# A change to a kernel

A Trainium2 kernel in Tile. Each change is traced through the code before it is run; then its result is given, and at the end why.

## The inputs

From the reference program:

~~~python
D_MODEL = 1024
BATCH = 1
SEQ = 1024
DEPTH = 1
DEC_BATCH = 8
DEC_SEQ = 8
PAST_LEN = 4096
PAGE_SIZE = 128
N_HEADS = 8
N_KV_HEADS = 2
HEAD_DIM = 64
GQA_GROUP = N_HEADS // N_KV_HEADS
IDX_HEADS = 8
IDX_DIM = 64
TOPK_MAX = 256
Q_BLOCK = 128
GLA_HEADS = 4
GLA_DK_TOT = D_MODEL // 2
GLA_DV_TOT = D_MODEL
GLA_DK = GLA_DK_TOT // GLA_HEADS
GLA_DV = GLA_DV_TOT // GLA_HEADS
GATE_RANK = 16
GATE_TAU = 16.0
GLA_CHUNK = 64
D_FF = 4 * D_MODEL
NORM_EPS = 1e-5
DN_ALPHA = (2 * DEPTH) ** 0.25
DN_BETA = (8 * DEPTH) ** -0.25
PROJ_SPLITS = (
    ('q_a', N_HEADS * HEAD_DIM),
    ('k_a', N_KV_HEADS * HEAD_DIM),
    ('v_a', N_KV_HEADS * HEAD_DIM),
    ('q_i', IDX_HEADS * IDX_DIM),
    ('k_i', IDX_DIM),
    ('w_i', IDX_HEADS),
    ('q_b', GLA_DK_TOT),
    ('k_b', GLA_DK_TOT),
    ('v_b', GLA_DV_TOT),
    ('g_b', GLA_DV_TOT),
    ('a_b', GATE_RANK),
    ('gate_a', D_MODEL),
    ('gate_b', D_MODEL),
)
kernel_name = 'dsa_gla_gated_hybrid_step'
def setup_inputs(seed: int = 0) -> dict:
    key = jax.random.key(seed)
    ks = jax.random.split(key, 24)
    f32 = jnp.float32
    n_pages = PAST_LEN // PAGE_SIZE
    used = DEC_BATCH * n_pages
    n_pool = used + max(1, used // 4)
    def nrm(k, shape, scale):
        return jax.random.normal(k, shape, f32) * scale
    page_table = jax.random.permutation(ks[0], n_pool)[:used].reshape(DEC_BATCH, n_pages).astype(jnp.int32)
    return {
        'x_prompt': nrm(ks[1], (BATCH, SEQ, D_MODEL), 1.0),
        'x_sample': nrm(ks[2], (DEC_BATCH, DEC_SEQ, D_MODEL), 1.0),
        'cache_k': nrm(ks[3], (DEPTH, n_pool, PAGE_SIZE, N_KV_HEADS, HEAD_DIM), 1.0),
        'cache_v': nrm(ks[4], (DEPTH, n_pool, PAGE_SIZE, N_KV_HEADS, HEAD_DIM), 1.0),
        'cache_kidx': nrm(ks[5], (DEPTH, n_pool, PAGE_SIZE, IDX_DIM), 1.0),
        'state_gla': nrm(ks[6], (DEPTH, DEC_BATCH, GLA_HEADS, GLA_DK, GLA_DV), 0.5),
        'page_table': page_table,
        'w_in': nrm(ks[7], (DEPTH, D_MODEL, D_IN), D_MODEL ** -0.5),
        'w_alpha2': nrm(ks[8], (DEPTH, GATE_RANK, GLA_DK_TOT), GATE_RANK ** -0.5),
        'b_alpha': nrm(ks[9], (DEPTH, GLA_DK_TOT), 0.1),
        'gla_norm_g': 1.0 + nrm(ks[10], (DEPTH, GLA_DV), 0.02),
        'w_attn_o': nrm(ks[11], (DEPTH, N_HEADS * HEAD_DIM, D_MODEL), (N_HEADS * HEAD_DIM) ** -0.5),
        'w_gla_o': nrm(ks[12], (DEPTH, GLA_DV_TOT, D_MODEL), GLA_DV_TOT ** -0.5),
        'w_out': nrm(ks[13], (DEPTH, D_MODEL, D_MODEL), DN_BETA * D_MODEL ** -0.5),
        'ln1_g': 1.0 + nrm(ks[14], (DEPTH, D_MODEL), 0.02),
        'ln1_b': nrm(ks[15], (DEPTH, D_MODEL), 0.02),
        'w_ff1': nrm(ks[16], (DEPTH, D_MODEL, D_FF), D_MODEL ** -0.5),
        'w_ff2': nrm(ks[17], (DEPTH, D_FF, D_MODEL), DN_BETA * D_FF ** -0.5),
        'ln2_g': 1.0 + nrm(ks[18], (DEPTH, D_MODEL), 0.02),
        'ln2_b': nrm(ks[19], (DEPTH, D_MODEL), 0.02),
    }
def setup_inputs(seed=0):
    import zlib
    import numpy as np
    out = dict(_drawn_inputs(seed))
    spreads = {}
    factors = {'gla_norm_g': 25.03,
     'ln1_g': 2.757,
     'ln1_b': 2.762,
     'ln2_g': 8.436,
     'ln2_b': 8.232,
     'cache_k': 3.815,
     'cache_v': 2.992,
     'cache_kidx': 3.147}
    for name, (base, spread) in spreads.items():
        noise = np.random.default_rng([zlib.crc32(name.encode()), seed]).standard_normal(out[name].shape)
        drawn = base * np.exp(spread * noise) if base else spread * noise
        out[name] = __import__('jax').numpy.asarray(drawn.astype(out[name].dtype))
    for name, factor in factors.items():
        out[name] = (out[name] * factor).astype(out[name].dtype)
    return out
~~~

## The kernel

This version passes the check below. Parts that the changes do not touch are left out, as marked.

~~~python
from collections import deque
from contextlib import ExitStack
import numpy as np
import concourse.bacc as bacc
import concourse.bass as bass
import concourse.tile as tile
from concourse import bass_utils, mybir
from concourse._compat import with_exitstack
from concourse.masks import make_identity
F32 = mybir.dt.float32
F32R = mybir.dt.float32r
BF = mybir.dt.bfloat16
# ... lines 13 to 15 left out
OP = mybir.AluOpType
# ... lines 17 to 19 left out
P = 128
TP = 1024
TS = 64
T = TP + TS
KT = 8
NB = 8
PAST = 4096
KEYS = PAST + TS
HALF = 2048
SW = HALF + TS
# ... lines 30 to 35 stand in the diff
NPG = 34
QIS = 4
NPX = 8
NBP = 32
NBS = 6
NRW = 6
# ... lines 42 to 55 left out
NAHL = 4
# ... lines 57 to 78 left out
def f32(ap):
    return ap.bitcast(F32)
def view(ap, offset, dims):
    return bass.AP(tensor=ap.tensor, offset=ap.offset + offset, ap=[list(d) for d in dims])
class Counted(Exception):
    pass
class Clock:
# ... lines 86 to 93 left out
        self.after = {}
# ... lines 95 to 99 left out
    def take(self, tile, name, tag, bufs):
        k = (name, self.seen.get((name, None), 0))
# ... lines 102 to 105 left out
        if self.uses:
            free = self.free.setdefault(tag, [0.0] * bufs)
            self.left[n] = (self.uses.get(k, 0), tag)
# ... lines 109 to 111 left out
            else:
                t = self.t["pe"] + 3.0
                self.owed[tag] = self.owed.get(tag, 0) + 1
                self.short.append((tag, name))
            self.after[n] = t
        return tile
    def drop(self, n):
        k = self.key.get(n)
# ... lines 120 to 122 left out
        if n in self.left:
# ... lines 124 to 126 left out
            else:
                del self.left[n]
                if self.owed.get(tag, 0):
                    self.owed[tag] -= 1
                else:
                    self.free[tag].append(self.used[n])
    @staticmethod
    def span(ap):
# ... lines 135 to 138 left out
        lo = ap.offset % max(d[0][0], 1)
        return name, lo, lo + 1 + sum((c - 1) * abs(s) for s, c in list(d)[1:])
    def ready(self, ap):
        name, lo, hi = self.span(ap)
        return max((t for a, b, t in self.written.get(name, ()) if a < hi and b > lo), default=0.0)
    def bank(self, tile):
        name = tile.tensor.name
        self.psum.add(name)
        free = [i for i in range(8) if self.banks[i] is None or self.banks[i] not in self.pinned]
        i = min(free, key=lambda i: self.used.get(self.banks[i], 0.0))
        self.after[name] = self.used.get(self.banks[i], 0.0)
        self.banks[i] = name
    def cost(self, e, op, outs, ins):
# ... lines 152 to 157 left out
        if e == "dve":
            return 0.069 + n * {"reciprocal": 0.00625, "tensor_tensor_scan": 0.0021}.get(op, 0.00104) + 0.06 * (aps > 3)
# ... lines 160 to 177 left out
    def note(self, e, op, a, k):
        ap = [x for x in a if isinstance(x, bass.AP)]
        outs = [k[n] for n in ("out", "accum_out") if isinstance(k.get(n), bass.AP)]
        ins = [x for n, x in k.items() if n not in ("out", "accum_out") and isinstance(x, bass.AP)]
        if isinstance(k.get("out"), bass.AP):
# ... lines 183 to 189 left out
        start = max([self.t[e]] + [self.ready(x) for x in ins] + [self.after.get(x.tensor.name, 0.0) for x in outs])
        held = e in self.shared and self.locks(e, op, outs, ins)
        if held:
            for lo, hi in self.shared["pool" if e == "dve" else "dve"]:
                if lo <= start < hi:
                    start = hi
        if e == "act" and "dma" not in op:
            f = {AF.Ln: 1, AF.Sqrt: 2, AF.Exp: 0, AF.Tanh: 0}.get(a[2] if len(a) > 2 else k.get("func"), self.table)
# ... lines 198 to 201 left out
        if held:
            self.shared[e].append((start, end))
        if "dma" in op:
            x = outs[0]
            n = x.size() if callable(x.size) else x.size
            self.ring[e] = max(self.ring.get(e, 0.0), end + 0.6) + 4 * n / 360e3
            if e == "sp":
                self.fly.append(self.ring[e])
            end = self.ring[e] + DMAL
        lag = LAGS.get(e, LAG) + (POOLLAG * (end - start) if e == "pool" and "dma" not in op else 0.0)
        for x in ins + outs:
            name = x.tensor.name
            self.used[name] = max(self.used.get(name, 0.0), end + lag)
        for x in outs:
            name, lo, hi = self.span(x)
            w = [r for r in self.written.get(name, ()) if not (lo <= r[0] and r[1] <= hi)]
            self.written[name] = w + [(lo, hi, end + lag)]
        for x in ins + outs:
            self.drop(x.tensor.name)
class Engine:
    def __init__(self, clock, raw, name):
        self.clock, self.raw, self.name = clock, raw, name
    def __getattr__(self, op):
        f = getattr(self.raw, op)
# ... lines 226 to 230 left out
class Stream:
# ... lines 232 to 240 left out
    def step(self):
# ... lines 242 to 249 left out
        elif y:
            self.need = y
class Order:
# ... lines 253 to 255 left out
    def add(self, gen, engines=("dve", "act"), slack=2.0, margin=None, at=None):
# ... lines 257 to 259 left out
    def run(self, until):
        c = self.clock
        while not all(s.done for s in list(until)):
            now = c.t["pe"]
            best = None
            for s in self.streams:
                w = s.when()
                if w is None:
                    continue
# ... lines 269 to 280 left out
def hybrid_step(ctx, tc, A, O, uses):
# ... lines 282 to 284 left out
    pe, dve, act, pool, sp = eng
    psum = ctx.enter_context(tc.tile_pool(name="psum", bufs=8, space=PSUM))
    dram = ctx.enter_context(tc.tile_pool(name="dram", bufs=1, space=DRAM))
# ... lines 288 to 294 left out
    at_s = [dram.tile([512, 2, 384], F32R, name=f"at_s{c}") for c in range(3)]
    ga_s = [dram.tile([2, P, T], F32, name=f"ga_s{f}") for f in range(8)]
    mk_s = dram.tile([P, 2 * T], BF, name="mk_s")
    def bank(name, pin=False):
        t = psum.tile([P, 512], F32, name=name, tag="bank", bufs=8)
        clock.bank(t)
        if pin:
            clock.pinned.add(t.tensor.name)
        return t
# ... lines 304 to 307 left out
    def xpage(name, dt=F32, shape=(P, 2, 384)):
# ... lines 309 to 312 left out
    env = locals()
    with ExitStack() as ph:
        front(ph, tc, env, A, O)
    with ExitStack() as ph:
        back(ph, tc, env, A, O)
# ... lines 318 to 321 left out
def front(ph, tc, env, A, O):
    nc = tc.nc
    clock = env["clock"]
    pe, dve, act, pool, sp = env["eng"]
    bank, unpin, const, idf = env["bank"], env["unpin"], env["const"], env["idf"]
    qa_s, ka_s, va_s, ob_s, at_s, ga_s = (env[n] for n in ("qa_s", "ka_s", "va_s", "ob_s", "at_s", "ga_s"))
    pgs = ph.enter_context(tc.tile_pool(name="pgs", bufs=1))
    env["deep"] = 1 << 30
    env["alone"] = ()
    gpool = ph.enter_context(tc.tile_pool(name="csg", bufs=1))
    phase = ph.enter_context(ExitStack())
    cs = [phase.enter_context(tc.tile_pool(name="csa", bufs=1, reuse_waits="tile"))]
    order = Order(clock)
    def page(name, dt=F32, shape=None):
        return clock.take(pgs.tile(shape or [P, T], dt, name=name, tag="pg", bufs=NPG), name, "pg", NPG)
# ... lines 337 to 359 left out
    sp.dma_start(ptab, view(A["page_table"], 0, [[0, P], [32, 8], [1, 32]]))
# ... lines 361 to 364 left out
    def w_load(i):
        src, kt, m = jobs[i][0]
        pages = []
        for k0 in range(0, kt, 1024 // m):
            kn = min(1024 // m, kt - k0)
            r = page(f"wr{i}_{k0}", F32, [P, kn, m])
            sp.dma_start(r, src[:, k0:k0 + kn, :])
            pages.append([r, None, kn])
        wt[i] = pages
    def w_split(i):
        for n, e in enumerate(wt[i]):
# ... lines 376 to 382 left out
    def w_get(i):
        while state["split"] <= min(i + (i not in env["alone"]), len(jobs) - 1):
            while state["dma"] <= min(state["split"] + (1 if i < env["deep"] else 2), len(jobs) - 1):
# ... lines 386 to 403 left out
    for c, (c0, n) in enumerate(CH):
# ... lines 405 to 442 left out
    raw = {}
# ... lines 444 to 446 left out
        raw[n] = l = page(f"kir{qq}{p}", F32R, [P, 1024])
        sp.dma_start(f32(l.rearrange("p (g k) -> p g k", g=8)),
                     view(ci_s[p // 2], (p % 2 * 64 + qq * 16) * 8192, [[P, P], [16384, 8], [1, P]]))
    for c, (c0, n) in enumerate(CH):
# ... lines 451 to 525 left out
    def fmajor(w, c, name):
        c0, n = CH[c]
        ps = bank(name, True)
# ... lines 529 to 535 left out
    def to_stacks(ps, c, st):
        c0, n = CH[c]
# ... lines 538 to 545 left out
    def qi_job(f):
        def run(w):
            st = [page(f"qi{2 * f + e}", F32R) for e in range(2)]
# ... lines 549 to 554 left out
    def misc_job(w):
        for c in range(3):
            c0, n = CH[c]
# ... lines 558 to 575 left out
    def qa_job(f):
        def run(w):
            st = [page(f"qa{2 * f + e}", F32R) for e in range(2)]
# ... lines 579 to 629 left out
    def idx_sample():
# ... lines 631 to 668 left out
        def sums(p, r, n, po, first, last):
# ... lines 670 to 712 left out
    def ka_job(w):
        st = [page(f"ka{i}", F32R) for i in range(4)]
        for c in range(3):
            c0, n = CH[c]
# ... lines 717 to 736 left out
    def va_job(w):
        vf[0] = page("vf")
        for c in range(3):
            c0, n = CH[c]
# ... lines 741 to 743 left out
        order.add(va_tail(vf.pop(0)), at=0)
# ... lines 745 to 764 left out
        def __init__(self, name, tiles, sign=0):
# ... lines 766 to 831 left out
        for qt in (0, 1):
# ... lines 833 to 835 left out
    def top_sample():
# ... lines 837 to 857 left out
        lo, hi, nx = g.m, gt_, gc
        dve.tensor_scalar(hi, g.u, 31, -1, op0=OP.arith_shift_right, op1=OP.bitwise_xor)
        dve.scalar_tensor_tensor(g.u, hi, 0x7fffffff, g.u, op0=OP.bitwise_and, op1=OP.bitwise_xor)
        dve.tensor_scalar(lo, g.u, 0xffff, None, op0=OP.bitwise_and)
        dve.tensor_scalar(lo, lo, 1.0, None, op0=OP.add)
        dve.tensor_scalar(hi, lo, 16, None, op0=OP.arith_shift_right)
        dve.tensor_scalar(nx, g.u, 16, None, op0=OP.arith_shift_right)
        dve.tensor_tensor(hi, hi, nx, op=OP.add)
        dve.tensor_scalar(hi, hi, 16, None, op0=OP.logical_shift_left)
        dve.tensor_scalar(lo, lo, 0xffff, None, op0=OP.bitwise_and)
        dve.tensor_tensor(nx, hi, lo, op=OP.bitwise_or)
# ... lines 869 to 876 left out
        ps = pairs(prt[:, 0:2])
# ... lines 878 to 894 left out
        ps = pairs(prt[:, 0:2])
# ... lines 896 to 921 left out
        sp.dma_start(env["mk_s"][:, :SW], mk["s"][:, :SW])
    G = [dict() for _ in range(4)]
    def qkb_job(h, key, scale):
        def run(w):
            t = page(f"g{key}{h}")
            for c in range(3):
                c0, n = CH[c]
                ps = yield from fmajor(w, c, f"{key}b{h}_{c}")
                act.activation(t[:, c0:c0 + n], ps[:, :n], AF.Copy, scale=scale)
            G[h][key] = t
        return run
    def vb_job(h):
        def run(w):
            v = [page(f"gv{h}{i}", F32, [P, 4, 256]) for i in range(2)] + [csg(f"gvs{h % 2}", [P, 256])]
            for t0 in range(0, 9, 2):
                ps = bank("psv", True)
                for t in range(t0, min(t0 + 2, 9)):
                    m = P if t < 8 else TS
# ... lines 940 to 944 left out
                else:
                    act.activation(v[2][:TS], ps[:TS, :256], AF.Copy)
            G[h]["v"] = v
        return run
    def gla_pre(h):
# ... lines 950 to 953 left out
        for c in range(3):
            c0, n = CH[c]
            s = slice(c0, c0 + n)
# ... lines 957 to 986 left out
    def gla(h):
# ... lines 988 to 993 left out
        ps = bank("psas")
        pe.matmul(ps[:TS, :TS], k[:, TP:T], q[:, TP:T], start=True, stop=True)
        pe.transpose(ps[:TS, P:2 * P], k[:, TP:T], idf)
        ats = csg("ats", [TS, TS])
        dve.tensor_tensor(ats, ps[:TS, :TS], bde, op=OP.mult)
        kts = csg("kts", [TS, P])
        act.activation(kts, ps[:TS, P:2 * P], AF.Copy)
        qz = small("gqz", 512).rearrange("p (a b) -> p a b", b=TS)
        pool.tensor_tensor(qz, q[:, None, TP:T].to_broadcast([P, 8, TS]), bcol, op=OP.mult)
        st = {}
        def half(i):
            st[i] = page(f"gst{i}", F32, [P, 4, 256])
            sp.dma_start(st[i], A["state"][4 * i:4 * i + 4, h].rearrange("b k v -> k b v"))
        half(0)
        def sample():
            po = bank("pos", True)
            dve.memset(ssq[64:128, 8:9], 1.0)
            yield [ats, vs[:TS]]
            pe.matmul(po[:TS, :256], ats, vs[:TS], start=True, stop=False)
            for i in range(2):
                kz = small("gkz", 512).rearrange("p (a b) -> p a b", b=P)
                pool.tensor_tensor(kz[:TS], kts[:, None, :].to_broadcast([TS, 4, P]),
                                   brow[:, 4 * i:4 * i + 4, None].to_broadcast([TS, 4, P]), op=OP.mult)
                yield [st[i], qz]
                for b in range(4):
                    pe.matmul(po[:TS, :256], qz[:, 4 * i + b, :], st[i][:, b, :], start=False, stop=i == 1 and b == 3)
                if i == 0:
                    half(1)
                for j in range(2):
                    yield [kz]
                    pu = bank("pus")
                    for x in range(2):
                        pe.matmul(pu[:, x * 256:(x + 1) * 256], kz[:TS, 2 * j + x, :], vs[:TS], start=True, stop=True)
                    for x in range(2):
# ... lines 1028 to 1031 left out
                        dve.scalar_tensor_tensor(st[i][:, b, :], st[i][:, b, :], la, u, op0=OP.mult, op1=OP.add)
                sp.dma_start(O["gla_s"][4 * i:4 * i + 4, h].rearrange("b k v -> k b v"), st[i])
            unpin(po)
            yield [po]
            act.activation(vs[:TS], po[:TS, :256], AF.Square, accum_out=ssq[:TS, 8:9])
            act.activation(vs[:TS], po[:TS, :256], AF.Copy)
# ... lines 1038 to 1055 left out
        at, kt = yield from quads(0)
# ... lines 1057 to 1102 left out
        for ci in range(9):
            v = (va, vb)[ci // 4][:, ci % 4, :] if ci < 8 else vs[:TS]
            m = P if ci < 8 else TS
# ... lines 1106 to 1109 left out
    def g_job(h, j):
        def run(w):
# ... lines 1112 to 1114 left out
            for c in range(3):
                c0, n = CH[c]
# ... lines 1117 to 1120 left out
                for tt in range(c0 // P, (c0 + n + P - 1) // P):
                    x0 = tt * P - c0
                    if tt < 8:
                        pe.transpose(po[:, x0:x0 + P], o[tt // 4][:, tt % 4, js], idf)
                    else:
                        pe.transpose(po[:, x0:x0 + TS], o[2][:TS, js], idf[:TS, :TS])
                dve.scalar_tensor_tensor(t[:, :n], t[:, :n], 1.0, pg[:, :n], op0=OP.add, op1=OP.mult)
                dve.scalar_tensor_tensor(t[:, :n], po[:, :n], gn5[:, j:j + 1], t[:, :n], op0=OP.mult, op1=OP.mult)
                sp.dma_start(ob_s[2 * h + j][:, c0:c0 + n], t[:, :n])
        return run
    def gate_job(f, i):
        def run(w):
            t = page(f"gate{i}{f}")
            for c in range(3):
                c0, n = CH[c]
                ps = yield from fmajor(w, c, f"gate{i}{f}_{c}")
                act.activation(t[:, c0:c0 + n], ps[:, :n], AF.Tanh, scale=0.5)
            sp.dma_start(ga_s[f][i], t)
        return run
    units = [(qt, 2 * g + hp) for g in range(2) for qt in range(7, -1, -1) for hp in range(2)]
# ... lines 1141 to 1143 left out
    def loadq(i):
        if i < len(units):
            qt, hp = units[i]
            qs[i] = clock.take(cs[0].tile([P, 2, P], F32R, name=f"qq{qt}{hp}", tag="qq", bufs=3), f"qq{qt}{hp}", "qq", 3)
            sp.dma_start(f32(qs[i]), f32(qa_s[2 * hp:2 * hp + 2, :, qt * P:(qt + 1) * P].rearrange("h p q -> p h q")))
# ... lines 1149 to 1156 left out
    def at_load():
        yield lambda: s_gl.done and s_tp.done and state["job"] >= mark["start"]
        phase.close()
        cs[0] = ph.enter_context(tc.tile_pool(name="csb", bufs=1, reuse_waits="tile"))
# ... lines 1161 to 1163 left out
    def at_soft():
# ... lines 1165 to 1168 left out
        def norm(x):
# ... lines 1170 to 1172 left out
            done.append((x[0], x[1], x[2]))
            if len(done) == 2:
                soft.append((x[0], [d[2] for d in done]))
# ... lines 1176 to 1178 left out
        for i, (qt, hp) in enumerate(units):
            yield lambda: len(soft) < 2
            loadq(i + 2)
            q = qs.pop(i)
            g = hp // 2
# ... lines 1184 to 1186 left out
            w = (qt + 1) * P
# ... lines 1188 to 1190 left out
            for h in range(2):
                p = pair[:, h] if w <= 512 else page("pp", F32, [P, TP])
                mx = tiny("mx", 4)
                for j in range(nk):
                    k0 = j * 512
                    n = min(512, w - k0)
                    yield [q, ka[0], ka[1]]
                    ps = bank("psq")
                    pe.matmul(ps[:, :n], q[:, h], ka[0][:, k0:k0 + n], start=True, stop=False)
                    pe.matmul(ps[:, :n], q[:, h], ka[1][:, k0:k0 + n], start=False, stop=True)
                    dve.tensor_tensor_reduce(out=p[:, k0:k0 + n], in0=ps[:, :n], in1=mk[qt][:, k0:k0 + n], scale=1.0, scalar=NEG,
# ... lines 1202 to 1205 left out
                fly.append(((qt, hp), h, p, mx))
# ... lines 1207 to 1218 left out
    def at_pv():
        tails = deque()
        def tail(qt, hp, po):
# ... lines 1222 to 1226 left out
            unpin(po)
            yield [o[:64]]
            hl = clock.take(cs[0].tile([P, 256], F32R, name="ahl", tag="ahl", bufs=NAHL), "ahl", "ahl", NAHL)
# ... lines 1230 to 1239 stand in the diff
                if tails[0][1] is None:
                    tails.popleft()
        for _ in units:
            yield lambda: len(soft) > 0
            (qt, hp), pd = soft[0]
            vp = kv["v", hp // 2]
            po = bank("pov", True)[:, :256]
            pend = deque()
            def flush(kt, m, hl, last):
                for j in range(m):
                    for e in range(2):
                        pe.matmul(po, vp[:, kt + j], hl[:, e, 256 * j:256 * j + 256],
                                  start=kt + j + e == 0, stop=last and j == m - 1 and e == 1)
            for kt in range(0, qt + 1, 2):
                yield pd
                m = min(2, qt + 1 - kt)
# ... lines 1256 to 1259 left out
                hl = page("phl", F32R, [P, 2, 512])
                act.activation(hl[:, 0, :256 * m], pt, AF.Copy)
                dve.tensor_sub(hl[:, 1, :256 * m], pt, f32(hl[:, 0, :256 * m]))
                pend.append((kt, m, hl))
# ... lines 1264 to 1275 left out
            tails.append([tail(qt, hp, po), ()])
            kv["pv"] = kv.get("pv", 0) + 1
# ... lines 1278 to 1282 left out
    def job(src, run, cond=None):
        jobs.append([src, run, cond])
# ... lines 1285 to 1294 left out
    def more_gates(n):
        for _ in range(n):
            if gates:
                f, i = gates.pop(0)
# ... lines 1299 to 1318 left out
    def ob_load():
        yield lambda: state["job"] >= merge_at - OBLEAD
        fly = deque()
        for j, s in enumerate((slice(0, 384), slice(384, T))):
            for k in range(8):
                if j == 0:
                    obr.append(page(f"obl{k}", F32R))
# ... lines 1326 to 1328 left out
                fly.append(f32(obr[k][:, s]))
                gone.append((k, s))
    def ob_split():
        for c, (c0, n) in enumerate(CH):
            s = slice(c0, c0 + n)
            for k in range(8):
                yield lambda: any(i == k and o.start <= s.start and s.stop <= o.stop for i, o in gone)
                yield [f32(obr[k][:, s])]
                if c == 0:
                    ob.append((page(f"obh{k}", F32R), obr[k]))
# ... lines 1339 to 1347 left out
    def gated_job(f):
        def run(w):
# ... lines 1350 to 1352 left out
            gt = gts.pop(f)
            for c in range(3):
                c0, n = CH[c]
                if c == 2 and late:
                    late.popleft()()
                s = slice(c0, c0 + n)
# ... lines 1359 to 1365 left out
            late.append(lambda: sp.dma_start(ga_s[f][1], gt))
        return run
    for f in range(8):
        job((A["wgo"][f], 8, P), gated_job(f))
    at = {}
    mix_at = len(jobs)
# ... lines 1372 to 1378 stand in the diff
            at[k, c] = (t[:, 0, :n], t[:, 1, :n])
    gp = {}
    sums = env["sums"] = []
# ... lines 1382 to 1388 stand in the diff
    def mix(i, w):
        f, c = divmod(i, 2)
        if c or i == 0:
            yield [x for k in range(4) for x in at[k, c]]
        if late and c == 0:
# ... lines 1394 to 1400 stand in the diff
        g, t = gp.pop(i)
        dve.scalar_tensor_tensor(g, g, 1.0, ps, op0=OP.add, op1=OP.mult)
# ... lines 1403 to 1409 stand in the diff
        act.activation(m[:, 0], g, AF.Copy, scale=0.5)
        dve.scalar_tensor_tensor(m[:, 1], g, 0.5, f32(m[:, 0]), op0=OP.mult, op1=OP.subtract)
        mg.append((m[:, 0], m[:, 1]))
# ... lines 1413 to 1419 left out
    mg, zt = [], {}
    resid = env["resid"] = []
    rsum = env["rsum"] = env["both"].tile([P, 384], F32, name="rsum", tag="rsum", bufs=1)
    project_at = len(jobs)
    def x_load(f):
        if f < 8:
            zt[f] = env["xpage"](f"zx{f}")
            sp.dma_start(zt[f], A["xT"][f:f + 2, :, 0:384].rearrange("f p t -> p f t"))
    def project_job(f):
        def run(w):
            if f % 2 == 0:
                x_load(f + 2)
            elif late:
                late.popleft()()
            yield [mg[7][1]]
            ps = bank("pwo", True)[:, :384]
            yield from mm3(ps, w[0], w[1], [x[0] for x in mg], [x[1] for x in mg])
# ... lines 1437 to 1441 left out
            elif f:
                pool.tensor_tensor(rsum, rsum, z[:, f % 2], op=OP.add)
            if f % 2:
                resid.append(z)
# ... lines 1446 to 1476 left out
    order.add(at_load(), at=0)
    order.add(ob_load(), engines=(), at=0)
    order.add(ob_split(), slack=1.0, at=2)
    s_pv = order.add(at_pv(), margin=M_PV, at=1)
    s_sf = order.add(at_soft(), margin=M_SF, at=2)
    env.update(ka_n=ka_n, v_n=v_n, ix_k=ix_k, ix_v=ix_v, p_b=p_b, p_q=p_q)
    order.run([s_ip, s_is])
    order.run(list(order.streams))
def back(ph, tc, env, A, O):
    nc = tc.nc
    pe, dve, act, pool, sp = env["eng"]
    clock, bank, unpin, const, lnp = (env[n] for n in ("clock", "bank", "unpin", "const", "lnp"))
    idf = env["idf"]
    order = Order(clock)
    at_s, ga_s = env["at_s"], env["ga_s"]
    ka_n, v_n, ix_k, ix_v, p_b, p_q = (env[n] for n in ("ka_n", "v_n", "ix_k", "ix_v", "p_b", "p_q"))
    pgs = ph.enter_context(tc.tile_pool(name="bpg", bufs=1, reuse_waits="tile"))
    def page(name, dt=F32R):
        return clock.take(pgs.tile([P, 2, 384], dt, name=name, tag="pg", bufs=NBP), name, "bpg", NBP)
    xpage = env["xpage"]
    def wide(name, dt=F32R, shape=(P, 2, 512)):
        return clock.take(pgs.tile(list(shape), dt, name=name, tag="cw", bufs=NCW), name, "bcw", NCW)
# ... lines 1499 to 1508 left out
    for name, shape, bufs in (("cw", [P, 2, 512], NCW), ("pg", [P, 2, 384], NBP), ("sm", [P, 384], NBS), ("bw", [P, 2, 512], NBW)):
        pgs.tile(shape, F32, name=f"first_{name}", tag=name, bufs=bufs)
    on = own("on", [P, P])
# ... lines 1512 to 1514 left out
    class Weights:
        def __init__(self, name, make):
            self.name, self.make = name, make
            self.src, self.raw, self.t, self.split = [], deque(), {}, 0
        def add(self, src, k):
            self.src.append((src, k))
            return len(self.src) - 1
        def load(self):
            i = self.split + len(self.raw)
            src, kt = self.src[i]
            rs = []
            if self is W and 3 <= i < 8:
                r = wide(f"{self.name}r{i}", F32, [P, 8, P])
                sp.dma_start(r, src)
                rs = [r[:, 0:4], r[:, 4:8]]
            for k in range(0, 0 if rs else kt, 4):
                r = clock.take(pgs.tile([P, 4, P], F32, name=f"{self.name}r{i}_{k}", tag="rw", bufs=NRW), f"{self.name}r{i}_{k}", "brw", NRW)
                sp.dma_start(r, src[:, k:k + 4, :])
                rs.append(r)
            self.raw.append(rs)
        def landed(self, n):
            return [r for rs in list(self.raw)[:n] for r in rs]
        def ahead(self, i, splits, raws):
            while self.split < min(i + splits + 1, len(self.src)):
                if not self.raw:
                    self.load()
                ts = self.t[self.split] = []
                for k, r in enumerate(self.raw.popleft()):
                    t = self.make(self.split)(f"{self.name}{self.split}_{k}", F32R, [P, 2, 4, P])
                    act.activation(t[:, 0], r, AF.Copy)
                    sub(t[:, 1], r, f32(t[:, 0]))
                    ts.append(t)
                self.split += 1
            while (n := self.split + len(self.raw)) < len(self.src) and sum(map(len, self.raw)) + self.src[n][1] // 4 <= raws:
                self.load()
        def get(self, i, splits=1, raws=4):
            self.ahead(i, splits, raws)
            ts = self.t.pop(i)
            return [t[:, 0, k, :] for t in ts for k in range(4)], [t[:, 1, k, :] for t in ts for k in range(4)]
# ... lines 1554 to 1562 stand in the diff
    def mm3(ps, w, r, ks=None):
        n = len(r)
        for k in ks or range(n):
            pe.matmul(ps, w[0][k], r[k][0], start=k == 0, stop=False)
            pe.matmul(ps, w[0][k], r[k][1], start=False, stop=False)
            pe.matmul(ps, w[1][k], r[k][0], start=False, stop=k == n - 1)
            if k % 2:
                yield ()
# ... lines 1571 to 1577 stand in the diff
            if k == 0:
                pm = bank("plm")
            pe.matmul(pm[:, :n], on, x, start=k == 0, stop=k == len(last))
# ... lines 1581 to 1598 left out
        for j, o in enumerate(off):
# ... lines 1600 to 1607 left out
        for j, o in enumerate(off):
# ... lines 1609 to 1611 left out
        for f in range(10):
            if f < 8:
                dve.scalar_tensor_tensor(z[f], z[f], lnp[:, gi, f:f + 1], r[:, :n], op0=OP.mult, op1=OP.mult)
                run.append(emit(f, z[f], lnp[:, gi + 1, f:f + 1]))
# ... lines 1616 to 1619 left out
        normed.add((tag, c))
    norms = []
    def norm(*a):
        norms.append(order.add(ln(*a), at=sum(not x.done for x in norms)))
    def add(s, z, f):
        if f == 1:
            pool.tensor_tensor(s, z[0], z[1], op=OP.add)
# ... lines 1627 to 1633 stand in the diff
            yield ()
            yield ()
            dve.scalar_tensor_tensor(t[:, 1, :n], z, b, f32(t[:, 0, :n]), op0=OP.add, op1=OP.subtract)
# ... lines 1637 to 1643 stand in the diff
            if f < 8:
                zt.append(make(f"z{f}{c}", F32))
                sp.dma_start(zt[-1][:, :, :n], A["xT"][f:f + 2, :, c0:c0 + n].rearrange("f p t -> p f t"))
        x_load(0)
        for f in range(8):
# ... lines 1649 to 1652 left out
            w = get(f)
            ps = bank("pwo", True)
            yield from mm3(ps[:, :n], w, [mg[k, c] for k in range(8)])
            unpin(ps)
            z.append(zt[f // 2][:, f % 2, :n])
            yield [z[f]]
            dve.scalar_tensor_tensor(z[f], z[f], ALPHA, ps[:, :n], op0=OP.mult, op1=OP.add)
            if f < 7 or c < 2:
                add(s[:, :n], z, f)
        norm(c, z, s[:, :n], 0, emit_h(c), 1)
# ... lines 1663 to 1674 stand in the diff
        norm(0, zs, env["rsum"], 0, emit_h(0), 1)
        yield from outputs(1, lambda f: W.get(f, 2, NRW), page)
    blocks = deque()
    used = []
    kraw, vraw = {}, {}
    tall = own("tall", [P, 4, TS])
# ... lines 1681 to 1683 left out
    def k_load(n):
# ... lines 1685 to 1687 left out
        r = wide(f"ckr{n}", F32)
# ... lines 1689 to 1696 left out
    def k_split(n):
        r = kraw.pop(n)
        h = wide(f"ckh{n}")
        l = wide(f"ckl{n}")
# ... lines 1701 to 1703 left out
    def v_load(n):
# ... lines 1705 to 1707 left out
        r = wide(f"cvr{n}", F32)
# ... lines 1709 to 1713 left out
    def at_scores():
        yield lambda: "start" in flags
        sp.dma_start(msk[:, :SW], env["mk_s"][:, :SW])
        for n in range(KAHEAD):
            k_load(n)
        cb3, cq3 = (wide(f"sel{i}", F32, [P, 1024])[:, :512] for i in range(2))
# ... lines 1720 to 1730 left out
        for p in range(4):
            aq = own("aq", [P, 8, 16], F32R)
            sp.dma_start(f32(aq), f32(env["qa_s"][:, :, TP + 16 * p:TP + 16 * p + 16].rearrange("h p q -> p h q")))
# ... lines 1734 to 1738 left out
            for g in range(2):
                for e in range(2):
                    for par in range(2):
                        r = ((par + e) % 2) * 64
                        x = q6[g * 64:g * 64 + 64, 0, e, 0, 4 * g + par:4 * g + par + 3:2, :]
                        x = view(x, 0, [x.ap[0], [256 + 64, 2], x.ap[1], x.ap[2]])
                        dve.tensor_copy(x, f32(aq[r:r + 64, 4 * g + par:4 * g + par + 3:2]).rearrange("p h (b q) -> p b h q", b=2))
                yield ()
            S = [None] * 4 + [own("ast", [P, TS], bufs=2)]
            mx = own("amx", [P, 9], bufs=2)
            sm = own("asm", [P, 8], bufs=2)
            def scores(ps, n, kb, k0, mcol):
                first = True
                for b2 in range(2):
                    kh, kl = kb[b2]
                    pe.matmul(ps[:, :n], qz[:, b2, 0], kh, start=first, stop=False)
                    pe.matmul(ps[:, :n], qz[:, b2, 0], kl, start=False, stop=False)
                    pe.matmul(ps[:, :n], qz[:, b2, 1], kh, start=False, stop=False)
                    first = False
                hf = min(k0 // HALF, 1)
                pe.matmul(ps[:, :n], selp[:, hf, p, :], msk[:, k0 - hf * HALF:k0 - hf * HALF + n], start=False, stop=True)
                i = k0 // 1024
                so, si = S[i][:, k0 - 1024 * i:k0 - 1024 * i + n], ps[:, :n]
# ... lines 1762 to 1764 left out
            for qq in range(4):
                yield lambda: len(used) >= 4 * (p - 1) + qq
                S[qq] = xpage(f"as{p}{qq}", F32, [P, 1024])
# ... lines 1768 to 1781 left out
            scores(ps, TS, [(ka_n[:, 0], ka_n[:, 1])] * 2, PAST, 8)
# ... lines 1783 to 1793 left out
            blocks.append(S)
    def at_values():
        for p in range(4):
# ... lines 1797 to 1799 left out
            def part(n, src, vb, first, last):
                m = P if n > 1 else TS
# ... lines 1802 to 1804 left out
                pl = xpage("ptl", F32R, [P, 4, 2, 2, 64])
# ... lines 1806 to 1810 left out
                for b2 in range(2):
                    for j in range(n):
                        pe.matmul(po[b2].rearrange("p (l d) -> p l d", l=2), pl[:m, j, b2], vb[b2][:m, :, j, :],
                                  start=first and j == 0, stop=last)
            for blk in range(8):
                n = p * 8 + blk
                r = vraw.pop(n)
                vb = []
                for b2 in range(2):
                    yield [r[:, b2]]
                    t = wide(f"cv{n}{b2}")
                    act.activation(t[:, 0], r[:, b2], AF.Copy)
                    sub(t[:, 1], r[:, b2], f32(t[:, 0]))
                    vb.append(t)
                if blk + VAHEAD < 8:
                    v_load(n + VAHEAD)
                x0 = (blk % 2) * 512
                yield from part(4, S[blk // 2][:, x0:x0 + 512], [t.rearrange("p e (j d) -> p e j d", j=4) for t in vb], blk == 0, False)
                if blk % 2:
                    used.append(0)
# ... lines 1831 to 1835 left out
            for b2 in range(2):
# ... lines 1837 to 1842 left out
                os_.append(o)
            for b2 in range(2):
# ... lines 1845 to 1847 left out
                pe.transpose(pt[:, :TS], os_[b2][:64], idf[:64, :64])
# ... lines 1849 to 1852 left out
        hl = [small(f"tahl{e}", F32R)[:, :4 * TS] for e in range(2)]
        t2 = tall.rearrange("p h q -> p (h q)")
        act.activation(hl[0], t2, AF.Copy)
# ... lines 1856 to 1869 stand in the diff
        gt = {}
        def gates(f):
            if f < 8:
                gt[f] = wide(f"gt{f}", F32, [P, 2, 384])
                sp.dma_start(gt[f][:, :, :n2], ga_s[f][:, :, c2:c2 + n2].rearrange("i p t -> p i t"))
        V.load(), V.load()
        at = []
        for k in range(4):
            t = wide(f"at{k}")
            sp.dma_start(f32(t[:, :, :n2]), f32(at_s[2][k * P:(k + 1) * P, :, :n2]))
            at.append((t[:, 0, :n2], t[:, 1, :n2]))
        gates(0), gates(1)
        def split(f):
            g = gt.pop(f)[:, 0, :n2]
            t = xpage(f"mg{f}2", F32R)
            act.activation(t[:, 0, :n2], g, AF.Copy, scale=0.5)
            dve.scalar_tensor_tensor(t[:, 1, :n2], g, 0.5, f32(t[:, 0, :n2]), op0=OP.mult, op1=OP.subtract)
            mg[f, 2] = (t[:, 0, :n2], t[:, 1, :n2])
        for f in range(8):
            yield V.landed(1 if f else 2)
            w = V.get(f, 1, 1)
            yield [w[1][3]] + [x for k in range(4) for x in at[k]]
            ps = bank("pma", True)
            yield from mm3(ps[:, :n2], w, at)
            unpin(ps)
            g, t = (gt[f][:, i, :n2] for i in range(2))
            yield [g]
            dve.scalar_tensor_tensor(g, g, 1.0, ps[:, :n2], op0=OP.add, op1=OP.mult)
            pool.tensor_tensor(g, g, t, op=OP.add)
            yield [g]
            split(f)
# ... lines 1901 to 1907 stand in the diff
                for k in ks:
                    if f == 0 or len(ks) > 1:
                        yield lambda: (k, c) in hc
                        yield [hc[k, c][1]]
                    h, l = hc[k, c]
                    pe.matmul(ps[f][:, :n], w[0][k], h, start=k == 0, stop=False)
                    pe.matmul(ps[f][:, :n], w[0][k], l, start=False, stop=False)
                    pe.matmul(ps[f][:, :n], w[1][k], h, start=False, stop=k == 7)
                if ks[-1] == 7:
                    unpin(ps[f])
# ... lines 1918 to 1930 stand in the diff
        t = page(f"a{f}{c}")
        act.activation(t[:, 0, :n], r[:, :n], AF.Copy)
# ... lines 1933 to 1939 stand in the diff
            for p, w in zip(ps, ws):
                yield from mm3(p[:, :n], w, r, ks)
        for f, p in enumerate(ps):
            unpin(p)
# ... lines 1944 to 1956 stand in the diff
        if first:
            h, l = hc[f, c]
            dve.scalar_tensor_tensor(o, f32(h), ALPHA, ps[:, :n], op0=OP.mult, op1=OP.add)
            dve.scalar_tensor_tensor(o, f32(l), ALPHA, o, op0=OP.mult, op1=OP.add)
        else:
# ... lines 1962 to 1978 stand in the diff
        for f in range(8):
            W.add(A["wff2"][f][:, k0:k0 + np_, :], np_)
# ... lines 1981 to 2021 stand in the diff
                        if f < 7 or c < 2:
                            add(s[c][:, :n], z[c], f)
                        if f == 7:
# ... lines 2025 to 2028 left out
    order.add(at_values(), margin=M_VA)
    order.add(at_scores(), margin=M_SC)
    order.add(merge(), margin=M_SD)
    order.add(main(), engines=())
# ... lines 2033 to 2035 left out
def arrange(inp):
    f = {k: np.asarray(v) for k, v in inp.items()}
    cont = np.ascontiguousarray
    x = np.concatenate([f["x_prompt"].reshape(TP, 1024), f["x_sample"].reshape(TS, 1024)], 0)
# ... lines 2040 to 2099 left out
~~~

## The check

Each version is built for the chip and then run in the instruction-level simulator with its race detector on. The run must end, and the outputs must be finite and agree with the reference within bounds. A version can fail by a data race, a semaphore race, a deadlock, NaN or inf, wrong values, a read of memory that it has not written, or a refusal by the build. The simulator fills memory that was never written with NaN and refuses most reads of bytes that still belong to an earlier tile. Tile gives a tile its slot at its first write; tiles of one tag take their slots in the order in which the code first writes them, while other ready work may be reordered; a deadlock over slots is found when the kernel is built. The race detector takes semaphore waits and drains, with what follows from them, as order. Queue order serves between TensorE's matmuls and transposes, except in the row-tile case below; on another engine it does not order a compute instruction's write after an earlier compute instruction's read, whatever the distance. It also counts as data races, when nothing orders them, two engines on one PSUM bank and 32-partition quadrant, reads included; two matmuls from different row tiles of one tiling mode into one bank and quadrant; and two Pool instructions in which different Q7 cores both read or both write the same 16 partitions, the cores being counted from each operand's start partition. A wait on an engine's compute instruction covers its earlier compute instructions. Most reads of SBUF or PSUM bytes last written under another tensor's name are refused, padding included.

## Change 1, to the kernel above

~~~diff
--- before.py
+++ after.py
@@ -30,6 +30,7 @@
 NPOOL = 320
 TOPK = 256
 CH = ((0, 384), (384, 384), (768, 320))
+BC = ((0, 384), (384, 352), (736, 352))
 BIG = float(2.0 ** 100)
 NEG = -3.0e38
 ALPHA = 2.0 ** 0.25
@@ -1230,10 +1231,11 @@
             act.activation(hl[0:64], o[:64], AF.Copy)
             sub(hl[64:128], o[:64], f32(hl[0:64]))
             yield [hl]
-            c, x0 = qt // 3, (qt % 3) * P
-            for e in range(2):
-                sp.dma_start(view(f32(at_s[c]), 2 * hp * 64 * 768 + e * 384 + x0, [[768, 64], [64 * 768, 2], [1, P]]),
-                             f32(hl[e * 64:e * 64 + 64].rearrange("p (h q) -> p h q", q=P)))
+            for c, (c0, n) in enumerate(BC):
+                lo, hi = max(qt * P, c0), min(qt * P + P, c0 + n)
+                for e in range(2 if lo < hi else 0):
+                    sp.dma_start(view(f32(at_s[c]), 2 * hp * 64 * 768 + e * 384 + lo - c0, [[768, 64], [64 * 768, 2], [1, hi - lo]]),
+                                 f32(hl[e * 64:e * 64 + 64].rearrange("p (h q) -> p h q", q=P)[:, :, lo - qt * P:hi - qt * P]))
         def step():
             while tails and all(clock.ready(x) <= clock.t["pe"] + 0.3 for x in tails[0][1]):
                 tails[0][1] = next(tails[0][0], None)
@@ -1372,7 +1374,7 @@
     env["deep"] = mix_at - DEEP
     env["alone"] = (merge_at,)
     def branch_load(c):
-        n = CH[c][1]
+        n = BC[c][1]
         for k in range(4):
             t = page(f"at{k}{c}", F32R, [P, 2, 384])
             sp.dma_start(f32(t[:, :, :n]), f32(at_s[c][k * P:(k + 1) * P, :, :n]))
@@ -1382,7 +1384,7 @@
     def gp_load(i):
         if i < 16:
             f, c = divmod(i, 2)
-            c0, n = CH[c]
+            c0, n = BC[c]
             t = page("mgp", F32, [P, 2, 384])
             gp[i] = t[:, 0, :n], t[:, 1, :n]
             sp.dma_start(t[:, :, :n], ga_s[f][:, :, c0:c0 + n].rearrange("i p t -> p i t"))
@@ -1394,7 +1396,7 @@
             late.popleft()()
         for x in range(2 if i == 0 else i + GAHEAD, i + GAHEAD + 1):
             gp_load(x)
-        ps = bank("pma", True)[:, :CH[c][1]]
+        ps = bank("pma", True)[:, :BC[c][1]]
         r = [at[k, c] for k in range(4)]
         yield from mm3(ps, w[0], w[1], [x[0] for x in r], [x[1] for x in r])
         unpin(ps)
@@ -1403,7 +1405,7 @@
         if c:
             if f % 2 == 0:
                 sums.append(env["xpage"](f"sum{f}"))
-            dve.tensor_tensor(sums[-1][:, f % 2], g, t, op=OP.add)
+            dve.tensor_tensor(sums[-1][:, f % 2, :BC[c][1]], g, t, op=OP.add)
             return
         dve.tensor_tensor(g, g, t, op=OP.add)
         m = page(f"mg{f}", F32R, [P, 2, 384])
@@ -1554,9 +1556,7 @@
     def w_tile(name, dt, shape):
         return clock.take(pgs.tile(shape, dt, name=name, tag="bw", bufs=NBW), name, "bbw", NBW)
     def place(i):
-        if 12 <= i < 20:
-            return xpage
-        return wide if (i < 12 or i >= last_at) and i % 4 >= 2 else w_tile
+        return wide if (i < 12 or (1, 2) in normed) and i % 4 >= 2 else w_tile
     flags = set()
     W = Weights("w", place)
     V = Weights("v", lambda i: wide)
@@ -1571,7 +1571,7 @@
     mg, hc, acc = {}, {}, {}
     normed = set()
     def ln(c, z, s, gi, emit, tag):
-        n = CH[c][1]
+        n = BC[c][1]
         last = z[7:] if c == 2 else []
         for k, x in enumerate([s] + last):
             yield [x]
@@ -1627,7 +1627,7 @@
         elif f:
             pool.tensor_tensor(s, s, z[f], op=OP.add)
     def emit_h(c):
-        n = CH[c][1]
+        n = BC[c][1]
         def emit(f, z, b):
             t = page(f"h{f}{c}") if c < 2 else xpage(f"h{f}{c}", F32R)
             act.activation(t[:, 0, :n], z, AF.Identity, bias=b)
@@ -1637,7 +1637,7 @@
             hc[f, c] = (t[:, 0, :n], t[:, 1, :n])
         return emit
     def outputs(c, get, make):
-        c0, n = CH[c]
+        c0, n = BC[c]
         z, zt = [], []
         s = small("ls")
         def x_load(f):
@@ -1663,12 +1663,12 @@
     for f in range(8):
         W.add(A["wout"][f], 8)
     def project():
-        raw, zs = ([x[f][:, i] for f in range(4) for i in range(2)] for x in (env["sums"], env["resid"]))
+        raw, zs = ([x[f][:, i, :BC[c][1]] for f in range(4) for i in range(2)] for c, x in ((1, env["sums"]), (0, env["resid"])))
         for _ in range(7):
             W.load()
         W.ahead(0, 0, NRW)
         for f in range(8):
-            st = page(f"mg{f}")
+            st = page(f"mg{f}")[:, :, :BC[1][1]]
             act.activation(st[:, 0], raw[f], AF.Copy, scale=0.5)
             dve.scalar_tensor_tensor(st[:, 1], raw[f], 0.5, f32(st[:, 0]), op0=OP.mult, op1=OP.subtract)
             mg[f, 1] = (st[:, 0], st[:, 1])
@@ -1856,14 +1856,14 @@
         dve.tensor_sub(hl[1], t2, f32(hl[0]))
         for g in range(2):
             for e in range(2):
-                pool.dma_start(view(f32(at_s[2]), g * 256 * 768 + e * 384 + 256, [[768, 64], [64 * 768, 4], [1, TS]]),
+                pool.dma_start(view(f32(at_s[2]), g * 256 * 768 + e * 384 + 288, [[768, 64], [64 * 768, 4], [1, TS]]),
                                f32(hl[e][g * 64:g * 64 + 64].rearrange("p (h q) -> p h q", h=4)))
         flags.add("samples")
     for f in range(8):
         V.add(A["wao"][f], 4)
     for f in range(8):
         V.add(A["wout"][f], 8)
-    c2, n2 = CH[2]
+    c2, n2 = BC[2]
     def merge():
         yield lambda: "samples" in flags
         yield [at_s[2]]
@@ -1901,7 +1901,7 @@
             gates(f + 2)
         yield from outputs(2, lambda f: V.get(8 + f, 1, 2), wide)
     def ff1_first(ws, c, a):
-        n = CH[c][1]
+        n = BC[c][1]
         ps = [bank("pf1", True) for _ in ws]
         for ks in [[k] for k in range(KFIRST)] + [list(range(KFIRST, 8))]:
             for f, w in enumerate(ws):
@@ -1918,13 +1918,13 @@
                     ff1_out(ps[f], f, c, a)
                 yield ()
     def ff1_unit(w, f, c, a):
-        n = CH[c][1]
+        n = BC[c][1]
         ps = bank("pf1", True)
         yield from mm3(ps[:, :n], w, [hc[k, c] for k in range(8)])
         unpin(ps)
         ff1_out(ps, f, c, a)
     def ff1_out(ps, f, c, a):
-        n = CH[c][1]
+        n = BC[c][1]
         r = small("fr")
         act.activation(r[:, :n], ps[:, :n], AF.Relu)
         dve.tensor_tensor(r[:, :n], r[:, :n], ps[:, :n], op=OP.mult)
@@ -1933,7 +1933,7 @@
         sub(t[:, 1, :n], r[:, :n], f32(t[:, 0, :n]))
         a[f, c] = (t[:, 0, :n], t[:, 1, :n])
     def ff2_pair(ws, c, a, np_):
-        n = CH[c][1]
+        n = BC[c][1]
         r = [a[k, c] for k in range(np_)]
         ps = [bank("pf2", True) for _ in ws]
         for ks in (range(np_ - 1), range(np_ - 1, np_)):
@@ -1944,13 +1944,13 @@
             ff2_out(p, f, c, True)
         yield ()
     def ff2_unit(w, f, c, a, np_, first):
-        n = CH[c][1]
+        n = BC[c][1]
         ps = bank("pf2", True)
         yield from mm3(ps[:, :n], w, [a[k, c] for k in range(np_)])
         unpin(ps)
         return ff2_out(ps, f, c, first)
     def ff2_out(ps, f, c, first):
-        n = CH[c][1]
+        n = BC[c][1]
         if first and f % 2 == 0:
             acc[f // 2, c] = page(f"acc{f}{c}", F32)
         o = acc[f // 2, c][:, f % 2, :n]
@@ -1962,17 +1962,17 @@
             dve.tensor_tensor(o, o, ps[:, :n], op=OP.add)
         return o
     def emit_y(c):
-        c0, n = CH[c]
+        c0, n = BC[c]
         def emit(f, z, b):
             act.activation(z, z, AF.Identity, bias=b)
             sp.dma_start(O["yT"][f][:, c0:c0 + n], z)
             yield ()
         return emit
-    plan = [((0, 1), k, 4) for k in range(0, 32, 4)] + [((2,), k, 8) for k in range(0, 32, 8)]
+    plan = [((0,), 0, 4), ((0,), 4, 4)] + [((0,), k, 8) for k in range(8, 32, 8)] + [((1, 2), k, 4) for k in range(0, 32, 4)]
     first = []
     for cc, k0, np_ in plan:
         first.append(len(W.src))
-        if cc == (2,) and k0 == 0:
+        if cc == (1, 2) and k0 == 0:
             last_at = first[-1]
         for f in range(np_):
             W.add(A["wff1"][k0 + f], 8)
@@ -1981,41 +1981,25 @@
     def feed():
         for i0, (cc, k0, np_) in zip(first, plan):
             a, z, s = {}, {c: [] for c in cc}, {}
-            if k0 == 0:
-                ws = {}
-                for c in cc:
-                    for f in range(np_ + 8):
-                        if c == cc[0]:
-                            ws[f] = W.get(i0 + f, 2 if c == 2 else min(2, np_ + 7 - f), NRW)
-                        if c == 1 and f in (np_ + 3, np_ + 6):
-                            W.ahead(i0 + np_ + 7, (f - np_) // 3, NRW)
-                        w = ws[f] if c < cc[-1] else ws.pop(f)
-                        if f < np_ == 4:
-                            w4 = [w] if f == 0 else w4 + [w]
-                            if f == 3:
-                                yield from ff1_first(w4, c, a)
-                        elif f < np_:
-                            if f == 0:
-                                yield lambda: (1, c) in normed
-                            yield from ff1_unit(w, f, c, a)
-                        elif f == np_:
-                            w0 = w
-                        elif f == np_ + 1:
-                            yield from ff2_pair((w0, w), c, a, np_)
-                        else:
-                            yield from ff2_unit(w, f - np_, c, a, np_, True)
+            def get(f):
+                return W.get(i0 + f, *((2, NRW) if (1, 2) in normed else ()))
+            if i0 == first[0]:
+                w4 = [W.get(i0 + f, min(2, 3 - f), 4) for f in range(4)]
+                yield from ff1_first(w4, 0, a)
+                del w4
                 flags.add("start")
-                continue
             else:
                 for f in range(np_):
-                    w = W.get(i0 + f, *((2, NRW) if cc == (2,) else ()))
+                    w = get(f)
                     for c in cc:
+                        if k0 == 0 and f == 0:
+                            yield lambda: (1, c) in normed
                         yield from ff1_unit(w, f, c, a)
             for f in range(8):
-                w = W.get(i0 + np_ + f, *((2, NRW) if cc == (2,) else ()))
+                w = get(np_ + f)
                 for c in cc:
-                    n = CH[c][1]
-                    z[c].append((yield from ff2_unit(w, f, c, a, np_, False)))
+                    n = BC[c][1]
+                    z[c].append((yield from ff2_unit(w, f, c, a, np_, k0 == 0)))
                     if k0 + np_ == 32:
                         if f == 0:
                             s[c] = small("ls")
~~~

### Trace

1. Hunks in order.
- New `BC`: columns 0-384, 384-736, 736-1088.
- `tail`: the `at_s` stores are cut by `BC`; `hl` (tag `ahl`) is sliced.
- `branch_load`, `gp_load`, `mix`: widths from `BC`; the `sums` write becomes `:352`.
- `place`: the `xpage` range 12..19 goes; `wide` (tag `cw`) is chosen by `(1, 2) in normed`.
- `ln`, `emit_h`, `outputs`: `BC` widths.
- `project`: `raw` and `st` at 352, `zs` at 384.
- Sample store into `at_s[2]`: offset 256 becomes 288; `c2, n2 = 736, 352`.
- `ff1_*`, `ff2_*`, `emit_y`: `BC` widths.
- `plan` and `feed`: chunk 0 alone first, then chunks 1 and 2; tags `pg`, `bw`, `cw`, `rw`, `bank`.

2. `tail` stores. Is every column of `at_s[c]` that is read also written?
- qt=0: c=0, lo 0, hi 128, offset 0. qt=2: columns 256-384, c=1 gives lo 384, hi 384, no DMA.
- qt=3, 4: c=1, offsets 0 and 128.
- qt=5 (640-768): c=1 takes 640-736, offset 256, width 96, ending at 352. c=2 takes 736-768, offset 0, width 32, source `[:, :, 96:128]`.
- qt=6: c=2, offset 32. qt=7: offset 160, ending at 288.
- Samples: 1024-736 = 288, plus 64 gives 352.
So `at_s[1]` and `at_s[2]` are filled on 0..352, which is what `branch_load(1)` and `merge` read with `:n` and `:n2`. Offsets stay below 384, inside half `e`. Shapes on both sides are [64, 2, hi-lo].

3. The qt=5 tail now issues four SP DMAs instead of two. They read `hl` and write disjoint DRAM ranges; Tile tracks both tiles. Whether anything delays `branch_load(1)` until the tails are traced is left out; `at_s[1]` is still fed by qt 3, 4, 5 only, so the set of producers is unchanged.

4. `mix`, c=1: `g`, `t` are 352 wide, `ps` is `[:, :352]`, `at[k, 1]` uses the `n` of `branch_load`, and the output `sums[-1][:, f % 2, :352]` matches. For c=0 all widths are 384, which fits `m[:, 0]`. `ga_s` has T=1088 columns, all written by `gate_job`; reads 384:736 and 736:1088 are inside.

5. `project`: the generator pairs `(1, sums)` and `(0, resid)`. `raw` reads only the 352 written columns, so the unwritten 32 are not touched. `st[:, 0]` is 352 wide, as is `ps[:, :n]` in `outputs(1)`. `rsum` is [P, 384] and belongs to chunk 0. `small` slots are [P, 384], enough for 352. Lines 1581-1611 of `ln` are left out; the printed part uses `n`.

6. PSUM: all outputs are at most 384 fp32, within the 512 that the Trainium skill, page "PSUM — Partial Sum Buffer", allows per bank. Each group opens with `start=k == 0` in a bank of its own. `ff1_first` pins 4 of 8 banks.

7. `feed` by hand. `W.src` holds 8 `wout` entries, so `first` = 8, 20, 32, 48, 64, then 80 (`last_at`), 92, ... 164.
- Block 0: `W.get(8..11)` with splits 2, 2, 1, 0 splits up to index 11. `ff1_first` writes `a[0..3, 0]`. The `continue` is gone, so the ff2 loop runs with `first = True` and creates `acc[f // 2, 0]` from `hc[f, 0]`, which `ff1_first` awaited with `(k, c) in hc`.
- Blocks k0=4, 8, 16, 24 accumulate; 24+8 = 32 triggers the norm of chunk 0. `wff1` indices 0..31 are each covered once.
- Block at 80: k0=0, f=0 waits `(1, 1)`, then `(1, 2)`; `first` is true for both chunks. Last block k0=28, 28+4 = 32 closes both.
Every `acc` tile is written with `first` before it is read. The values are complete.

8. Removed waits. The old `(1, c) in normed` wait sat only on the `np_ == 8` path; chunk 1 was covered by `ff1_first`. Both chunks now have the wait, and `normed.add` follows the emit loop, so `hc[k, c]` exists at trace time.

9. Can `(1, 2)` be reached? It needs `merge`, which needs `"samples"`, which needs `at_scores`, which needs `"start"`. The flag is set after `ff1_first`, before any wait on chunk 2. It is now set earlier than before. The trace has no cycle.

10. Tag `bw`. Indices 12..79 now all go to `w_tile` while `(1, 2)` is not normed. An ff1 weight (kt 8) is two tiles; with `splits=1` the current and next weight hold 4. In block 0, indices 8, 9 hold 4 `bw` tiles and 10, 11 hold 4 `cw` tiles; the splits stop at 11, so index 12 is first written after the `ff1_first` matmuls are traced. At index 80, `get(0)` holds 80 and 81 (4 tiles) across the wait for `(1, 2)`. These are `bw`, which `V` does not use (`wide` only), so `merge` is not starved. `NBW` is left out.

11. Tag `rw`. `get` with default `raws=4` prefetches up to 4 raw tiles of `NRW = 6`, and these stay held while `feed` waits for `(1, 2)`. `V` takes `rw` too: `V.load(), V.load()` of kt 4 is 2 tiles, `V.get(8 + f, 1, 2)` keeps at most 2 prefetched, and the split loop loads only `if not self.raw`. 4+2 = 6 fits exactly. Once `(1, 2)` is normed, `W` takes all 6; by then `V` has split all 16 weights. With `np_ == 8` a `wff2` weight counts 2, and the bound `<= raws` still holds.

12. Tag `pg`, 32 slots. During chunk 0: `mg*1` 8 until `outputs(1)` ends, z pages 4, `h*0` 8, `a` 4 or 8, `acc` 4, `h*1` 8. `mg` and `h*1` overlap little: the emit follows the last `mm3`. Peak with `np_ = 8`: h0 8 + h1 8 + a 8 + acc 4 = 28, and 32 if z pages were still live; those free after the norm of chunk 1, which needs no `a` slot. If all 8 `mg` were live beside all of these: 8+4+8+4+4+8 = 36, over the limit; but `mg` ends with `outputs(1)`. In the second phase: h1 8, a 8, acc 8, acc0 4 = 28; `h*2` sits in `xpage`. The order of `project` and `feed` in `main` is left out.

13. Tag `xpage` loses the weights 12..19, which eases it. Tag `cw` is no longer taken by `W` from a fixed index but only after the cache and merge work ends. No tile shape grows, so SBUF space is unchanged.

14. Weighing. No printed line gives a race, an unwritten read or a wrong column. The remaining risk is a slot deadlock at build on `rw`, `pg` or `bw`, with constants partly unseen. The riskiest new access is the read of `at_s[2][..., :352]` in `merge`, closed by the qt=5 split with `lo - c0` and the offset `+ 288`. The forecast is a pass.

Verdict before the run: it passes the check (chance of passing: 77 in 100).

### Result

The version passed the check.

## Why change 1 passed

A near version deadlocked:

~~~text
DeadlockException: Deadlock detected!
Tile v0_0_17377 (needed by I-17378, InstActivation from kernel.py::228) is waiting for a slot of tag 'cw' of pool 'bpg' (bufs=8); all of that tag's slots are held by at0_17365, at1_17367, at2_17369, at3_17371, gt0_17373, gt1_17375, w82_0_16212, w82_1_16215.
Tile vr2_0_17383 (needed by I-17384, InstDMACopy from kernel.py::228) is waiting for a slot of tag 'rw' of pool 'bpg' (bufs=6); all of that tag's slots are held by vr0_0_17361, vr1_0_17363, wr83_0_16161, wr83_4_16163, wr84_0_16218, wr85_0_16220.
If the tiles on a line above must be live at the same time, raise bufs= for their tag or give some of them another tag.
[cut]
~~~

From that version to this one:

~~~diff
--- before.py
+++ after.py
@@ -1557,5 +1557,5 @@
         return clock.take(pgs.tile(shape, dt, name=name, tag="bw", bufs=NBW), name, "bbw", NBW)
     def place(i):
-        return wide if (i < 12 or i >= last_at) and i % 4 >= 2 else w_tile
+        return wide if (i < 12 or (1, 2) in normed) and i % 4 >= 2 else w_tile
     flags = set()
     W = Weights("w", place)
@@ -1983,5 +1983,5 @@
             a, z, s = {}, {c: [] for c in cc}, {}
             def get(f):
-                return W.get(i0 + f, 2, NRW if 2 in cc and (k0 or f) else 4)
+                return W.get(i0 + f, *((2, NRW) if (1, 2) in normed else ()))
             if i0 == first[0]:
                 w4 = [W.get(i0 + f, min(2, 3 - f), 4) for f in range(4)]
~~~

The weak place is `W`'s weight prefetch while `feed` stops on `yield lambda: (1, c) in normed` for chunk 2. That wait ends only after `merge`, which needs tags `cw` and `rw` itself. The message gives the rule: a tile cannot get its first write while every slot of its tag is held, and here two of the `cw` holders, `w82_0` and `w82_1`, are freed only after `merge`.

In the near version, `i >= last_at` with splits 2 made `get(0)` at index 80 split weight 82 into `wide`. `w82_0` and `w82_1`, plus four `at` and two `gt` tiles, filled all 8 `cw` slots. `v0_0` got none, so `merge` could not finish and weight 82 was never consumed. The `rw` line likely follows from this: `vr0_0` and `vr1_0` are freed only by those splits, and `W` holds the other four.

In the passing version, `W.get(i0 + f, *((2, NRW) if (1, 2) in normed else ()))` uses `splits=1` until chunk 2 is normed, so only 80 and 81 are split. `place` returns `w_tile` for these two in both versions; its hunk would matter for 82. `merge` then needs 6 `cw` slots plus 2 for `v0_0` and `v1_0`, exactly 8. Either hunk alone was not run. The original kernel's `feed` reached `last_at` only after the ff1 and ff2 matmuls on chunks 0 and 1.

On a chip. No chip run of this version is shown, and a pass in the simulator leaves that open.

The trace in hindsight. The forecast was right. Steps 10 and 13 decided it: 80 and 81 stay in `bw`, and `cw` is free for `merge`. The trace named the `at_s[2]` read as riskiest and left `cw` out of its risk list, yet `cw` is where the near version broke.

Step 11 holds at "4+2 = 6 fits exactly": `V.get(f, 1, 1)` splits raw 0 and 1 before it loads raw 2, and the `wout` loads keep at most 2 raw tiles unsplit. `V` therefore needs 2 slots beside `W`'s 4, provided that its splits get their `cw` slots.
Step 13, "no longer taken by `W` from a fixed index": indices below 12 with `i % 4 >= 2` still use `wide`.

Steps 3, 5, 10 and 12 rested on left-out lines. The pass settles the `pg`, `bw` and `rw` doubts.

To carry over. When a change makes one stream wait for another while holding prefetched tiles, count per tag the slots held at that wait plus the peak the awaited stream needs. Compare that sum with `bufs`.
